# A change to a kernel

A Trainium2 kernel in raw Bass. Each change is traced through the code before it is run; then its result is given, and at the end why.

## The inputs

From the reference program:

~~~python
D_MODEL = 1024
BATCH = 1
SEQ = 256
DEPTH = 2
DEC_BATCH = 8
DEC_SEQ = 4
PAST_LEN = 1024
PAGE_SIZE = 128
HG_HEADS = 4
HG_DIM = 128
HG_WIDTH = HG_HEADS * HG_DIM
SSM_HEADS = 8
SSM_HEAD_DIM = 64
SSM_WIDTH = SSM_HEADS * SSM_HEAD_DIM
SSM_GROUPS = 2
SSM_STATE = 128
SSM_CONV = 4
SSM_CONV_DIM = SSM_WIDTH + 2 * SSM_GROUPS * SSM_STATE
ATT_WINDOWS = (128, 512, 2048)
ATT_DILATIONS = (1, 4, 16)
ATT_N_GROUPS = 3
ATT_HEADS = 4
ATT_HEAD_DIM = 64
ATT_WIDTH = ATT_HEADS * ATT_HEAD_DIM
ATT_KEYS = 128
ATT_BLOCK = 128
ATT_SCALE = ATT_HEAD_DIM ** -0.5
SCAN_CHUNK = 64
OFF_HG = 0
OFF_SSM = OFF_HG + 4 * HG_WIDTH
OFF_ATT = OFF_SSM + SSM_WIDTH + SSM_CONV_DIM + SSM_HEADS
OFF_GATE = OFF_ATT + ATT_N_GROUPS * 3 * ATT_WIDTH
N_IN = OFF_GATE + 3 * D_MODEL
D_FF = 11 * D_MODEL // 4
N_EXPERTS = 8
TOP_K = 2
D_FF_EXPERT = 7 * D_MODEL // 2
N_DENSE = (DEPTH + 1) // 2
N_MOE = DEPTH // 2
EPS = 1e-6
kernel_name = 'hybrid_hgrn2_ssd_dilated_decoder_step'
~~~

The reference program's inputs, by name, type and shape:

~~~text
x_prompt: float32 [1, 256, 1024]
x_sample: float32 [8, 4, 1024]
state_hgrn: float32 [2, 8, 4, 128, 128]
state_ssm: float32 [2, 8, 8, 64, 128]
state_conv: float32 [2, 8, 3, 1024]
cache_kv_w128: float32 [2, 8, 128, 2, 4, 64]
cache_kv_w512: float32 [2, 8, 512, 2, 4, 64]
cache_kv_w2048: float32 [2, 8, 1024, 2, 4, 64]
w_in: float32 [2, 1024, 8968]
mix_norm: float32 [2, 1024]
hgrn_lb_logits: float32 [2, 512]
hgrn_norm: float32 [2, 128]
ssm_conv_w: float32 [2, 4, 1024]
ssm_conv_b: float32 [2, 1024]
ssm_dt_bias: float32 [2, 8]
ssm_a_log: float32 [2, 8]
ssm_d: float32 [2, 8]
ssm_norm: float32 [2, 512]
att_q_norm: float32 [2, 3, 64]
att_k_norm: float32 [2, 3, 64]
w_out_hgrn: float32 [2, 512, 1024]
w_out_ssm: float32 [2, 512, 1024]
w_out_att: float32 [2, 256, 1024]
w_o: float32 [2, 1024, 1024]
ffn_norm: float32 [2, 1024]
w_ffn_up: float32 [1, 1024, 5632]
w_ffn_down: float32 [1, 2816, 1024]
w_router: float32 [1, 1024, 8]
w_moe_up: float32 [1, 8, 1024, 7168]
w_moe_down: float32 [1, 8, 3584, 1024]
~~~

## The kernel

This version passes the check below. Parts that the changes do not touch are left out, as marked.

~~~python
from contextlib import ExitStack
import concourse.bass as bass
from concourse import mybir
F32 = mybir.dt.float32
I32 = mybir.dt.int32
U32 = mybir.dt.uint32
ALU = mybir.AluOpType
ACT = mybir.ActivationFunctionType
AX = mybir.AxisListType
P = 128
D = 1024
KT = D // P
TP, DB, DS = 256, 8, 4
TS = DB * DS
T = TP + TS
DEPTH = 2
# ... lines 17 to 19 left out
TAIL = CONV - 1
NEXP = 8
# ... lines 22 to 32 left out
BLK = [(0, 128), (128, 128), (256, 32)]
LEVELS = [1, 2, 4, 8, 16, 32, 64, 128]
PADW = TAIL + TP
PADT = PADW + DB * (TAIL + DS)
CW = PADT - TAIL
SLAB = 2048
RING = 4
# ... lines 40 to 45 stand in the diff
NS_HG, NS_SSM, NS_AG, NS_OUT, NS_WO = 8, 6, 21, 5, 4
N_PROJ = 2 * (NS_HG + NS_SSM + NS_AG)
# ... lines 48 to 71 left out
def hybrid_decoder(nc, x_prompt, x_sample, state_hgrn, state_ssm, state_conv, cache_kv_w128, cache_kv_w512,
# ... lines 73 to 78 left out
    with ctx:
        def sb(name, shape, dt=F32):
            return ctx.enter_context(nc.sbuf_tensor(name, shape, dt))
        def sem(name):
            return ctx.enter_context(nc.semaphore(name))
        mem = sb("mem", [P, 18816 + 16384 + RING * SLAB])
        arena = mem[:, 0:18816]
        over = mem[:, 18816:18816 + 16384]
        ring = mem[:, 18816 + 16384:18816 + 16384 + RING * SLAB]
        slot = [ring[:, i * SLAB:(i + 1) * SLAB] for i in range(RING)]
        xT = sb("xT", [P, KT, T])
# ... lines 90 to 92 left out
        eslot = [mem[:, MOE0 + i * ESLAB:MOE0 + (i + 1) * ESLAB] for i in range(MRING)]
        def view(base, at, *shape):
            n = 1
            for s in shape:
                n *= s
            v = base[:, at:at + n]
            if len(shape) == 2:
                v = v.rearrange("p (a b) -> p a b", a=shape[0])
            elif len(shape) == 3:
                v = v.rearrange("p (a b c) -> p a b c", a=shape[0], b=shape[1])
            return v
# ... lines 104 to 156 left out
        whole = [view(arena, 4608, 9, 256), view(arena, 6912, 9, 256), view(hflat, 0, 9, 256),
                 view(arena, 11520, 9, 256), view(arena, 13824, 9, 256), view(arena, 16128, 9, 256)]
# ... lines 159 to 165 left out
        pT2 = view(arena, 9216 + 5 * P, 4, P)
        pTn = view(arena, 9216 + 9 * P, AG, P)
# ... lines 168 to 183 stand in the diff
        top = view(arena, 10008, 3, NEXP)
# ... lines 185 to 196 stand in the diff
        rounds = arena[0:1, 10832:10833].bitcast(I32)
        rstd = arena[:, 10836:10836 + T]
        assert 10836 + T <= MOE0
# ... lines 200 to 217 left out
        reset = sb("reset", [P, T])
# ... lines 219 to 225 stand in the diff
        hv = sb("hv", [SH, DEPTH, 3])
        wdt = sb("wdt", [P, KT, SH])
        dskip = sb("dskip", [P, DEPTH, 4])
# ... lines 229 to 232 left out
        bank = [ctx.enter_context(nc.psum_tensor(f"bank{i}", [P, 512], F32)) for i in range(8)]
        signals = {name: sem(name) for name in PER | FFN_PER}
        raised = dict.fromkeys(PER | FFN_PER, 0)
        def at(name, L, k=1):
            return signals[name], L * PER[name] + k
        def at_norm(name, L, which, k=1):
# ... lines 239 to 247 left out
        bank_filled = [sem(f"bank_filled{i}") for i in range(8)]
        bank_drained = [sem(f"bank_drained{i}") for i in range(8)]
        slab_in = [sem(f"slab_in{i}") for i in range(RING)]
        st_out = sem("st_out")
        ident_ready, consts_ready, vecs_in, x_in = map(sem, ("ident_ready", "consts_ready", "vecs_in", "x_in"))
        lb_ready, wdt_in, cstate_in, stored = map(sem, ("lb_ready", "wdt_in", "cstate_in", "stored"))
# ... lines 254 to 262 left out
        jobs, fills = {}, [0] * 8
        def job(key, b):
            assert key not in jobs, key
            jobs[key] = (b, fills[b])
            fills[b] += 1
# ... lines 268 to 400 left out
        for L in range(DEPTH):
            job(("vecs", L), 4)
        for L in range(DEPTH):
            job(("dskip", L), 4)
        for L in range(DEPTH):
            plan_mixer(L)
            if L == 0:
# ... lines 408 to 415 stand in the diff
        def drained(key):
            b, n = jobs[key]
            return bank_drained[b], n + 1
        def psum(key):
            return bank[jobs[key][0]]
# ... lines 421 to 462 left out
        for L in range(DEPTH):
            plan_slabs(L)
        first_slab = [0, NS_MIX + NS_DENSE]
        def slab(n, nr, w):
# ... lines 467 to 485 stand in the diff
            loop_raised[name] += 1
            return loop_signals[name], 1
        def expert(r, e):
            return r * NEXP + e
        def advance(eng, *names):
            for name in names:
                eng.sem_inc(loop_signals[name], LOOP[name])
        eslabs = []
        for part in ("A", "B"):
            steps = [(0, 2), (2, 2), (4, 2), (6, 2)] if part == "A" else [(0, 3), (3, 3), (6, 2)]
# ... lines 496 to 500 left out
        slab_here = [sem(f"slab_here{i}") for i in range(MRING)]
# ... lines 502 to 513 left out
        def _(sp):
# ... lines 515 to 524 left out
            def store(dst, src):
                sp.dma_start(dst, src).then_inc(stored, 16)
                stores[0] += 1
# ... lines 528 to 543 left out
            for L in range(DEPTH):
# ... lines 545 to 621 left out
                for g, dst in enumerate((p_kv128, p_kv512, p_kv2048)):
                    for b in range(2):
                        if g == 0 and b == 0:
                            continue
                        r = dst[L, 0].rearrange("w two h d -> w (two h d)")
                        store(r[(b * P if g else 0):(b * P if g else 0) + P, :], kvtok[:, b, g, :])
# ... lines 628 to 641 stand in the diff
                        if n >= MRING:
# ... lines 643 to 648 stand in the diff
                            w = 4 * (FA if kind[1] == "A" else FB)
# ... lines 650 to 660 stand in the diff
                sp.wait_ge(s0_in[i], 16 * 4 * DEPTH)
                sp.wait_ge(h0_in[i], 16 * 4 * DEPTH)
        @block.gpsimd
        def _(pool):
            count = [0]
            def step(ins):
                count[0] += 1
                ins.then_inc(pool_order, 1)
                pool.wait_ge(pool_order, count[0])
# ... lines 670 to 672 left out
            gp = nc.gpsimd
# ... lines 674 to 724 left out
            for L in range(DEPTH):
# ... lines 726 to 771 left out
                for m in range(KT):
                    for br in range(2):
# ... lines 774 to 779 stand in the diff
            opened = [0] * 8
            n_slab = [0]
            def open_bank(key):
                b, n = jobs[key]
                assert opened[b] == n, key
                opened[b] += 1
                if n > 0:
                    pe.wait_ge(bank_drained[b], n)
                return bank[b]
            def close_bank(ins, key):
                ins.then_inc(bank_filled[jobs[key][0]], 1)
            def put(out, lhsT, rhs, start=True, stop=True):
                return mm(out, lhsT, rhs, start=start, stop=stop, skip_group_check=True)
            def turn(out, in_):
                k, m = in_.shape
                if m == P:
                    return nc.tensor.transpose(out, in_, ident[0:k, 0:k])
                return put(out, in_, ident[0:k, 0:k])
# ... lines 798 to 836 left out
            def token_rows(key, src, blk, tiles, fourfold=True):
                t0, n = BLK[blk]
# ... lines 839 to 1279 left out
            def mixer(L):
# ... lines 1281 to 1333 left out
                        sample_heads(L, pair - 1)
# ... lines 1335 to 1340 stand in the diff
                    w = take_slab(KT, 256)
# ... lines 1342 to 1355 left out
            def router_tile(m):
                if m == 0:
                    pe.wait_ge(w_router_in, 16)
# ... lines 1359 to 1361 left out
                pe.wait_ge(router_x, m + 1)
# ... lines 1363 to 1367 left out
                pe.wait_ge(router_sq, m + 1)
# ... lines 1369 to 1373 left out
                for b, (t0, n) in enumerate(BLK):
                    key = ("htok", b, m // 4)
                    rows = open_bank(key) if m % 4 == 0 else psum(key)
# ... lines 1377 to 1379 left out
            def dense(L):
# ... lines 1381 to 1397 left out
                for m in range(KT):
                    acc = open_bank(("down", L, m))
                    for half in range(2):
                        w = take_slab(h, P)
                        for k in range(h):
                            if m == 0:
                                pe.wait_ge(*drained(("up", L, half * h + k, 1)))
# ... lines 1405 to 1417 left out
            pe.wait_ge(vecs_in, 16 * 14 * DEPTH)
            for L in range(DEPTH):
                acc = open_bank(("vecs", L))
                ins = turn(acc[:, 0:V_N], arena[0:V_N, 3 * D + P * L:3 * D + P * L + P])
                close_bank(ins, ("vecs", L))
            for L in range(DEPTH):
# ... lines 1424 to 1431 stand in the diff
                for c in range(b + 1):
                    rows = P if c < b else n
                    to = ones[0:P, 0:n] if c < b else causal[0:n, 0:n]
                    put(acc[0:n, 8 * b:8 * b + 8], to, chosen[0:rows, c, :], b == 0, False)
# ... lines 1436 to 1481 stand in the diff
                        kind, k0, nk = eslabs[n]
                        f = FA if kind[1] == "A" else FB
                        pe.wait_ge(*eslab_in(it, n))
                        w = eslab_view(n)
                        for i in range(nk):
                            k = k0 + i
                            strips = w[:, i, :].rearrange("p (j q c) -> p q j c", q=4, c=32)
# ... lines 1489 to 1495 stand in the diff
                        pe.wait_ge(*eslab_in(it, n))
                        w = eslab_view(n)
                        for i in range(4):
                            t = 4 * c + i
                            for b in range(TT):
                                for o in range(4):
                                    ins = put(bank[y_bank[b // 2]][32 * o:32 * o + 32, 256 * (b % 2):256 * (b % 2) + 256],
# ... lines 1503 to 1522 stand in the diff
                    for n in range(8, 11):
                        slab_product(n, gate_bank)
# ... lines 1525 to 1563 stand in the diff
            def step(ins):
                count[0] += 1
                ins.then_inc(act_order, 1)
                act.wait_ge(act_order, count[0])
# ... lines 1568 to 1573 left out
            def empty(ins, key):
                ins.then_inc(bank_drained[jobs[key][0]], 1)
                act.wait_ge(*drained(key))
            def fn(out, in_, f, **kw):
                return nc.scalar.activation(out, in_, f, **kw)
            def copy_out(out, key, src):
                act.wait_ge(*filled(key))
                empty(fn(out, src, ACT.Copy), key)
# ... lines 1582 to 1844 left out
            for L in range(DEPTH):
                vr = arena[:, 3 * D + P * L:3 * D + P * L + P]
                rows = [(V_MIX, mix_norm[L].rearrange("(a p) -> a p", p=P)),
# ... lines 1848 to 1866 left out
            for L in range(DEPTH):
# ... lines 1868 to 1871 left out
                empty(fn(vecs[:, L, V_SN:V_N], psum(key)[:, V_SN:V_N], ACT.Copy), key)
            for L in range(DEPTH):
# ... lines 1874 to 1884 stand in the diff
                ins.then_inc(router_sq, 1)
                act.wait_ge(router_sq, m + 1)
                if m == 5:
                    token_copies(0)
            step(fn(t_ln[:, 0:1], eps[:, :], ACT.Ln))
            key = ("sums", 0)
# ... lines 1891 to 1897 stand in the diff
            token_copies(1)
            act.wait_ge(top_apart, 1)
# ... lines 1900 to 1915 stand in the diff
                        ex, f, n = (exA, FA, done_after["gA"]) if part == "A" else (exB, FB, done_after["gB"])
                        act.wait_ge(*lat("m_slab", it, n))
# ... lines 1918 to 1938 stand in the diff
            ve = nc.vector
            def step(ins):
                count[0] += 1
                ins.then_inc(dve_order, 1)
                dve.wait_ge(dve_order, count[0])
# ... lines 1944 to 1946 left out
            def empty(ins, key):
                ins.then_inc(bank_drained[jobs[key][0]], 1)
                dve.wait_ge(*drained(key))
            def tt(out, a, b, op):
                return ve.tensor_tensor(out, a, b, op)
# ... lines 1952 to 1978 left out
            def hgrn_inputs(L):
# ... lines 1980 to 1998 left out
                dst = xpad[:, :, PADW:PADT].rearrange("p m (b c) -> p m b c", b=DB)[:, :, :, 0:TAIL]
# ... lines 2000 to 2279 left out
            def mixer(L):
# ... lines 2281 to 2343 left out
                    sample_heads(L, pair)
# ... lines 2345 to 2352 stand in the diff
                    say(tt(gates[:, m, :], gates[:, m, :], gates[:, 16 + m, :], ALU.add), "mixed_ready", L, m + 1)
                for m in range(KT):
# ... lines 2355 to 2363 left out
                    if L == DEPTH - 1:
                        g = V_FFN + m
                        ins = ve.tensor_scalar(hT[:, m, :], xT[:, m, :], vecs[:, L, g:g + 1], None, ALU.mult)
                        ins.then_inc(router_x, 1)
                        dve.wait_ge(router_x, m + 1)
# ... lines 2369 to 2484 left out
            step(tt(pick, iota[:, 0:NEXP].unsqueeze(1).unsqueeze(1).to_broadcast([P, 3, 2, NEXP]),
                    topf[:, :, 0:2].unsqueeze(3).to_broadcast([P, 3, 2, NEXP]), ALU.is_equal))
# ... lines 2487 to 2557 stand in the diff
                        ex, f, k0 = (exA, FA, 0) if part == "A" else (exB, FB, TT)
                        for b in range(TT):
                            x = ex[:, b, :]
                            dve.wait_ge(*lat("m_exp", it, k0 + b + 1))
                            sigmoid_times(x, x, bank[b][:, 0:f]).then_inc(*lup("m_gated"))
                    def hidden(part):
                        ex, f, k0 = (exA, FA, 0) if part == "A" else (exB, FB, TT)
                        dve.wait_ge(*lat("m_gated", it, k0 + TT))
                        dve.wait_ge(*lat("m_slab", it, done_after["u" + part]))
                        for b in range(TT):
                            halved(ex[:, b, :], ex[:, b, :], bank[3 + b][:, 0:f], ALU.mult).then_inc(*lup("m_hid"))
                        t0 = 0 if part == "A" else 4 * FA // P
                        for b in range(TT):
# ... lines 2571 to 2597 stand in the diff
        'cache_kv_w2048', 'w_in', 'mix_norm', 'hgrn_lb_logits', 'hgrn_norm', 'ssm_conv_w', 'ssm_conv_b',
# ... lines 2599 to 2604 left out
def kernel(**inputs):
# ... lines 2606 to 2611 left out
    for name in _INS:
        a = _np.ascontiguousarray(inputs[name])
        arrays[f"in_{name}_dram"] = a
        args.append(nc.dram_tensor(f"in_{name}_dram", a.shape, _mybir.dt.from_np(a.dtype), kind="ExternalInput").ap())
    for i, shape in enumerate(_OUTS):
        args.append(nc.dram_tensor(f"out_{i}_dram", shape, _mybir.dt.float32, kind="ExternalOutput").ap())
# ... lines 2618 to 2620 left out
~~~

## The check

Each version is built for the chip and then run in the instruction-level simulator with its race detector on. The run must end, and the outputs must be finite and agree with the reference within bounds. A version can fail by a data race, a semaphore race, a deadlock, NaN or inf, wrong values, a read of memory that it has not written, or a refusal by the build. The simulator fills memory that was never written with NaN and refuses most reads of bytes that still belong to an earlier tile.

## Change 1, to the kernel above

~~~diff
--- before.py
+++ after.py
@@ -40,6 +40,7 @@
 ESLAB = 4608
 MRING = 7
 CAP = 96
+OFF_END = 8192.0
 TT = CAP // 32
 FA, FB = 512, 384
 V_MIX, V_FFN, V_CW, V_CB, V_SN, V_HN, V_LB, V_QN, V_KN, V_N = 0, 8, 16, 48, 56, 60, 61, 65, 68, 71
@@ -168,16 +169,17 @@
         om = [view(over, 2304 + 512 * i, 2, 256) for i in range(2)]
         assert 14592 + AG * 4 * P == 16128 and NKEY + AG * P <= 1400
         qsq = yall[:, 4:8, :]
-        yrows = view(arena, 0, 3, D)
-        htok = view(arena, 6912, 3, D)
         xsq = view(arena, 4608, KT, T)
         hidT = view(arena, 0, TT, FE // P, 32)
-        PM_GAP = 10280 - 3456
-        Pm = [view(arena, 3456 + PM_GAP * i, 3, CAP) for i in range(2)]
-        Pm_pair = arena[:, 3456:3456 + 2 * PM_GAP].rearrange("p (e x) -> p e x", e=2)
-        Pc = view(arena, 3744, 3, TT, P)
-        Cm = view(arena, 4896, TT, T)
-        exB = view(arena, 5760, TT, FB)
+        hraw = view(arena, 3456, KT * CAP)
+        htok = view(arena, 6912, 3, D)
+        htokv = view(arena, 6912, 3, 4, KT * 32)
+        xrow = [xT[:, :, :].rearrange("p k t -> p (k t)")[:, D * b:D * b + D] for b in range(2)]
+        xrow.append(view(arena, 5888, D))
+        ylo = [eslot[0][:, 0:D], eslot[0][:, D:2 * D], eslot[1][:, 0:D]]
+        yhi = [eslot[0][:, 2 * D:3 * D], eslot[0][:, 3 * D:4 * D], eslot[1][:, D:2 * D]]
+        exB = view(arena, 4224, TT, FB)
+        assert 4224 + TT * FB <= 5888
         exA = view(hflat, 0, TT, FA)
         yb = view(hflat, TT * FA, TT, 256)
         lg = view(arena, 9984, 3, NEXP)
@@ -185,12 +187,16 @@
         topi = view(arena, 10032, 3, NEXP).bitcast(U32)
         topf = view(arena, 10056, 3, NEXP)
         chosen = view(arena, 10096, 3, NEXP)
-        comb = view(arena, 10120, 3, NEXP)
-        rank = view(arena, 10148, 3, NEXP)
-        rw = view(arena, 10176, 4, 3)
-        t_ln, t_rstd, t_root = (arena[:, 10192 + 4 * i:10195 + 4 * i] for i in range(3))
-        pick = view(arena, 10208, 3, 2, NEXP)
-        spread = view(arena, 10568, 3, NEXP)
+        rw = view(arena, 10120, 4, 3)
+        t_ln, t_rstd = (arena[:, 10132 + 4 * i:10135 + 4 * i] for i in range(2))
+        pick = view(arena, 10140, 3, 2, NEXP)
+        prod = view(arena, 10188, 3, 2, NEXP)
+        two = lambda i: view(arena, 10236 + 6 * i, 3, 2)
+        order2, first_slot, rank2, near, place, weight2, masked = (two(i) for i in range(7))
+        slot_row = two(7).bitcast(I32)
+        hi_7, hi_at = arena[:, 10284:10287], arena[:, 10287:10290]
+        slot_early, slot_late = arena[:, 10290:10293].bitcast(I32), arena[:, 10293:10296].bitcast(I32)
+        lo_a, lo_b = arena[:, 10296:10299], arena[:, 10299:10302]
         route = arena[:, 9984:10592]
         rcount = arena[0:1, 10764:10768]
         wr = view(arena, 10768, KT, NEXP)
@@ -219,7 +225,7 @@
         iota = sb("iota", [P, P])
         steps = sb("steps", [P, 5 * T])
         dts = steps[0:SH, :].rearrange("p (i t) -> p i t", i=5)
-        hg = [view(arena, 2688, KT, CAP), view(steps, 0, KT, CAP)]
+        hg = [view(arena, 2688, TT, KT, 32), view(steps, 0, TT, KT, 32)]
         kb_half = [v[0:64, 5:9, :] for v in whole] + [view(steps[0:64, :], 0, 4, 256), view(over[0:64, :], 1280, 4, 256)]
         vecs = sb("vecs", [P, DEPTH, V_N])
         lb = sb("lb", [P, DEPTH, 2, 4])
@@ -408,8 +414,8 @@
                 plan_dense(L)
         job(("rank", 0), 4)
         for b in range(3):
-            job(("y", b, 0), (0, 2, 0)[b])
-            job(("y", b, 1), (1, 7, 1)[b])
+            for k in range(2):
+                job(("xrow", b, k), ((5, 6), (7, 3), (0, 1))[b][k])
         def filled(key):
             b, n = jobs[key]
             return bank_filled[b], n + 1
@@ -467,19 +473,27 @@
             return slot[n % RING][:, 0:nr * w].rearrange("p (k n) -> p k n", k=nr)
         def tail4(v):
             return v.rearrange("p (b i) -> p b i", i=DS)
-        def load_rounds(eng):
+        xslots = nc.dram_tensor("xslots", (NEXP * CAP, D), F32).ap()
+        yslots = nc.dram_tensor("yslots", (NEXP * CAP, D), F32).ap()
+        def slots_of(v, e):
+            return [v[CAP * e:CAP * e + CAP, 256 * q:256 * q + 256].rearrange("(p b) c -> p b c", b=TT) for q in range(4)]
+        def load_rounds(eng, end):
             eng.wait_ge(rounds_ready, 1)
-            return eng.value_load(rounds, min_val=1, max_val=-(-T // CAP))
+            eng.reg_load(end, rounds)
         block = ctx.enter_context(nc.Block())
-        LOOP = dict(m_pick=1, m_sel=1, m_gathered=2, m_hg=4, m_turned=1, m_weights=TT, m_scattered=8, m_added=8,
-                    m_slab=21, m_exp=2 * TT, m_gated=2 * TT, m_hid=2 * TT, m_hidT=2 * TT, m_y=2)
+        LOOP = dict(m_hgT=1, m_slab=21, m_exp=2 * TT, m_gated=2 * TT, m_hid=2 * TT, m_hidT=2 * TT, m_y=2)
         loop_signals = {name: sem(name) for name in LOOP}
         loop_raised = dict.fromkeys(LOOP, 0)
-        (htok_zeroed, w_router_in, rounds_ready, rank_moved, dve_loop, top_apart, top_exp, chosen_ready, router_x,
-         router_sq, token_rstd) = map(
-            sem, ("htok_zeroed", "w_router_in", "rounds_ready", "rank_moved", "dve_loop", "top_apart", "top_exp",
-                  "chosen_ready", "router_x", "router_sq", "token_rstd"))
-        NDVE = 4 * NEXP + 7
+        (w_router_in, rounds_ready, dve_loop, top_apart, top_exp, chosen_ready, router_x, router_sq, token_rstd) = map(
+            sem, ("w_router_in", "rounds_ready", "dve_loop", "top_apart", "top_exp", "chosen_ready", "router_x",
+                  "router_sq", "token_rstd"))
+        (x_seeded, tok_half0, tok_half1, slots_ready, x_scattered, x_here, y_out, y_added, out_stored,
+         pool_step) = map(
+            sem, ("x_seeded", "tok_half0", "tok_half1", "slots_ready", "x_scattered", "x_here", "y_out", "y_added",
+                  "out_stored", "pool_step"))
+        lo_here = [sem(f"lo_here{b}") for b in range(3)]
+        hi_here = [sem(f"hi_here{b}") for b in range(3)]
+        NDVE = 9
         def lat(name, it, k):
             return loop_signals[name], (it + 1) * LOOP[name] + k
         def lup(name):
@@ -628,14 +642,18 @@
                 for g, dst in enumerate((s_kv128, s_kv512, s_kv2048)):
                     store(dst[L].rearrange("b i two h d -> (b i) (two h d)"), kvtok[0:TS, 2, g, :])
                 kv_out[L] = stores[0]
+                if L == 0:
+                    for i in range(3):
+                        sp.dma_start(xslots[TP * i:TP * i + TP, :], x_prompt[0]).then_inc(x_seeded, 16)
+                    sp.dma_start(yslots[CAP * (NEXP - 1):CAP * NEXP, :], x_prompt[0, 0:CAP, :]).then_inc(x_seeded, 16)
             weights_until(len(slabs) - 1)
             sp.wait_ge(*filled(("oT", DEPTH - 1)))
             sp.dma_start(wr, w_router[0].rearrange("(k p) e -> p k e", p=P)).then_inc(w_router_in, 16)
             weights_until(len(slabs))
             up_v = w_moe_up[0].rearrange("e (k p) n -> p e k n", p=P)
             down_v = w_moe_down[0].rearrange("e (k p) n -> p e k n", p=P)
-            nr = load_rounds(sp)
-            with sp.Fori(0, nr) as r:
+            end = sp.alloc_register("sp_rounds")
+            with sp.Fori(0, end) as r:
                 for e in range(NEXP):
                     it = expert(r, e)
                     for n, (kind, k0, nk) in enumerate(eslabs):
@@ -643,6 +661,8 @@
                             sp.wait_ge(*eslab_used(it, n - MRING))
                         else:
                             sp.wait_ge(*eslab_used(it - 1, n - MRING + len(eslabs)))
+                        if e == 0 and n == 4:
+                            sp.wait_ge(x_scattered, 96 * (r + 1))
                         if kind == "d":
                             src = down_v[:, e, k0:k0 + nk, :]
                         else:
@@ -650,11 +670,12 @@
                             col0 = (FE if kind[0] == "u" else 0) + (0 if kind[1] == "A" else 4 * FA)
                             src = up_v[:, e, k0:k0 + nk, col0:col0 + w]
                         sp.dma_start(eslab_view(n), src).then_inc(slab_here[n % MRING], 16)
-            for b, (t0, n) in enumerate(BLK):
-                dst = y_prompt[0, t0:t0 + n, :] if t0 < TP else y_sample.rearrange("b i d -> (b i) d")
-                for k in range(2):
-                    sp.wait_ge(*drained(("y", b, k)))
-                store(dst, yrows[0:n, b, :])
+                    if e == 1:
+                        load_rounds(sp, end)
+                for b, (t0, n) in enumerate(BLK):
+                    dst = y_prompt[0, t0:t0 + n, :] if t0 < TP else y_sample.rearrange("b i d -> (b i) d")
+                    sp.wait_ge(y_added, 6 * r + 4 + b)
+                    sp.dma_start(dst, xrow[b][0:n, :]).then_inc(out_stored, 16)
             sp.wait_ge(stored, 16 * stores[0])
             sp.wait_ge(st_out, 16 * 2 * DEPTH)
             for i in range(2):
@@ -774,6 +795,40 @@
                         pool.wait_ge(*drained(("out", L, br, m)))
                     say(gp.tensor_tensor(gates[:, m, :], gates[:, m, :], gates[:, 8 + m, :], ALU.add),
                         "two_summed", L, m + 1)
+            def put_rows(dst, slots, src):
+                return gp.indirect_dma_start(dst, bass.IndirectOffsetOnAxis(ap=slots, axis=0), src, None,
+                                             bounds_check=last_row, oob_is_err=False)
+            def get_rows(dst, slots, src):
+                return gp.indirect_dma_start(dst, None, src, bass.IndirectOffsetOnAxis(ap=slots, axis=0),
+                                             bounds_check=last_row, oob_is_err=False)
+            pool.wait_ge(token_rstd, 1)
+            pool.wait_ge(tok_half0, 3)
+            for b, (t0, n) in enumerate(BLK):
+                half = htokv[0:n, b, :, 0:P]
+                step(gp.tensor_tensor(half, half, t_rstd[0:n, b:b + 1].unsqueeze(2).to_broadcast([n, 4, P]), ALU.mult))
+            pool.wait_ge(tok_half1, 3)
+            pool.wait_ge(x_seeded, 64)
+            last_row = pool.alloc_register("last_row")
+            pool.reg_mov(last_row, NEXP * CAP - 1)
+            end = pool.alloc_register("pool_rounds")
+            with pool.Fori(0, end) as r:
+                pool.wait_ge(slots_ready, r + 1)
+                pool.sem_inc(pool_step, 1)
+                for b, (t0, n) in enumerate(BLK):
+                    for k in range(2):
+                        put_rows(xslots, slot_row[0:n, b, k:k + 1], htok[0:n, b, :]).then_inc(x_scattered, 16)
+                load_rounds(pool, end)
+                last = expert(r, NEXP - 1)
+                pool.wait_ge(y_out, 64 * last)
+                pool.wait_ge(*lat("m_slab", last, 16))
+                pool.sem_inc(pool_step, 1)
+                for b, (t0, n) in enumerate(BLK):
+                    get_rows(ylo[b][0:n, :], slot_row[0:n, b, 0:1], yslots).then_inc(lo_here[b], 16)
+                    get_rows(yhi[b][0:n, :], slot_early[0:n, b:b + 1], yslots).then_inc(hi_here[b], 16)
+                pool.wait_ge(y_out, 64 * last + 64)
+                pool.sem_inc(pool_step, 1)
+                for b, (t0, n) in enumerate(BLK):
+                    get_rows(yhi[b][0:n, :], slot_late[0:n, b:b + 1], yslots).then_inc(hi_here[b], 16)
         @block.tensor
         def _(pe):
             mm = nc.tensor.matmul
@@ -1335,6 +1390,8 @@
                 sample_heads(L, 3)
                 pe.wait_ge(*drained(("att_o", L, 1)))
                 pe.wait_ge(*drained(("oT", L)))
+                if L == DEPTH - 1:
+                    pe.sem_inc(loop_signals["m_slab"], 16)
                 n_slab[0] += 4
                 proj_slab(L, [("out", L, 2, m) for m in range(KT)], 2, yall[:, 8:10, :])
                 for s in range(NS_WO):
@@ -1424,8 +1481,17 @@
                 mixer(L)
                 if L == 0:
                     dense(L)
+            def turn_rows(b):
+                t0, n = BLK[b]
+                for k in range(2):
+                    acc = open_bank(("xrow", b, k))
+                    for i in range(4):
+                        ins = turn(acc[0:n, P * i:P * i + P], xT[:, 4 * k + i, t0:t0 + n])
+                    close_bank(ins, ("xrow", b, k))
             pe.wait_ge(*drained(("wo", 1, KT - 1)))
-            advance(pe, "m_slab")
+            pe.sem_inc(loop_signals["m_slab"], LOOP["m_slab"] - 16)
+            turn_rows(0)
+            turn_rows(1)
             acc = open_bank(("rank", 0))
             pe.wait_ge(chosen_ready, 1)
             for b, (t0, n) in enumerate(BLK):
@@ -1436,46 +1502,15 @@
             for b, (t0, n) in enumerate(BLK):
                 ins = put(acc[0:1, 32:32 + NEXP], ones[0:n, 0:1], chosen[0:n, b, :], False, b == 2)
             close_bank(ins, ("rank", 0))
-            for k in range(6):
-                pe.wait_ge(*drained(("htok", k // 2, k % 2)))
+            turn_rows(2)
+            for b in range(3):
+                for k in range(2):
+                    pe.wait_ge(*drained(("xrow", b, k)))
+            pe.wait_ge(*drained(("htok", 2, 1)))
             pe.wait_ge(*drained(("rank", 0)))
-            advance(pe, "m_gathered", "m_turned", "m_scattered")
             gate_bank, up_bank, y_bank = (0, 1, 2), (3, 4, 5), (6, 7)
-            nr = load_rounds(pe)
-            def gather(it, banks, m0):
-                for i in range(2 * len(banks)):
-                    m = m0 + i
-                    acc = bank[banks[i // 2]][:, 2 * CAP * (i % 2):2 * CAP * (i % 2) + 2 * CAP]
-                    for b in range(3):
-                        ins = put(acc.rearrange("p (e c) -> p e c", e=2), htok[:, b, P * m:P * m + P],
-                                  Pm_pair[:, :, CAP * b:CAP * b + CAP], b == 0, b == 2)
-                    if i % 2:
-                        ins.then_inc(*lup("m_gathered"))
-            def gather_most(it):
-                pe.wait_ge(*lat("m_pick", it, 2))
-                pe.wait_ge(*lat("m_gated", it, 0))
-                gather(it, (0, 1, 2), 0)
-            def gather_rest(it):
-                pe.wait_ge(*lat("m_hg", it, 2))
-                gather(it, (0,), 6)
-            scatter_bank = up_bank + y_bank[0:1]
-            def scatter(it, j):
-                if j == 0:
-                    pe.wait_ge(*lat("m_weights", it, TT))
-                    pe.wait_ge(*lat("m_hid", it, 2 * TT))
-                    pe.wait_ge(*lat("m_y", it, 2))
-                for b in range(TT):
-                    for q in range(4):
-                        if j == 1 and b == 0:
-                            pe.wait_ge(*lat("m_added", it, q + 1))
-                        r = slice(32 * q, 32 * q + 32)
-                        ins = put(bank[scatter_bank[q]][:, 0:T], yb[r, b, P * j:P * j + P], Cm[r, b, :],
-                                  b == 0, b == TT - 1)
-                        if b == TT - 1:
-                            ins.then_inc(*lup("m_scattered"))
-            with pe.Fori(0, nr) as r:
-                gather_most(expert(r, 0))
-                gather_rest(expert(r, 0))
+            end = pe.alloc_register("pe_rounds")
+            with pe.Fori(0, end) as r:
                 for e in range(NEXP):
                     it = expert(r, e)
                     def slab_product(n, out):
@@ -1489,7 +1524,7 @@
                             for b in range(TT):
                                 for q in range(4):
                                     acc = bank[out[b]][32 * q:32 * q + 32, 0:f].rearrange("t (j c) -> t j c", c=32)
-                                    ins = put(acc, hg[e % 2][:, k, 32 * b:32 * b + 32], strips[:, q], k == 0, k == KT - 1)
+                                    ins = put(acc, hg[e % 2][:, b, k, :], strips[:, q], k == 0, k == KT - 1)
                         ins.then_inc(*lup("m_slab"))
                     def slab_down(n):
                         c = eslabs[n][1] // 4
@@ -1503,20 +1538,11 @@
                                               hidT[:, b, t, :], w[:, i, 256 * o:256 * o + 256],
                                               t == 0 and b % 2 == 0, t == 27)
                         ins.then_inc(*lup("m_slab"))
-                    if e % 2 == 0:
-                        pe.wait_ge(*lat("m_hg", it, 8))
+                    pe.wait_ge(*lat("m_hgT", it, 1))
+                    pe.wait_ge(*lat("m_gated", it - 1, 2 * TT))
                     for n in range(4):
                         slab_product(n, gate_bank)
-                        if n < 2 and e > 0:
-                            scatter(it - 1, n)
-                        if n == 2:
-                            pe.wait_ge(*lat("m_sel", it, 1))
-                            for b in range(TT):
-                                pe.wait_ge(*lat("m_added", it - 1, 5 + b))
-                                for tb, (t0, nt) in enumerate(BLK):
-                                    ins = turn(bank[up_bank[b]][:, t0:t0 + nt], Pc[0:nt, tb, b, :])
-                            ins.then_inc(*lup("m_turned"))
-                    pe.wait_ge(*lat("m_weights", it, TT))
+                    pe.wait_ge(*lat("m_hid", it - 1, 2 * TT))
                     for n in range(4, 8):
                         slab_product(n, up_bank)
                     pe.wait_ge(*lat("m_gated", it, TT))
@@ -1525,39 +1551,14 @@
                     pe.wait_ge(*lat("m_hid", it, TT))
                     for n in range(11, 14):
                         slab_product(n, up_bank)
-                    pe.wait_ge(*lat("m_added", it - 1, 8))
+                    pe.wait_ge(*lat("m_y", it - 1, 2))
                     pe.wait_ge(*lat("m_hidT", it, TT))
                     for n in range(14, 21):
                         slab_down(n)
-                        if n == 15 and e % 2 and e < NEXP - 1:
-                            gather_most(it + 1)
-                        if n == 18 and e % 2 and e < NEXP - 1:
-                            gather_rest(it + 1)
                         if n == 17:
                             pe.wait_ge(*lat("m_hidT", it, 2 * TT))
-                last = expert(r, NEXP - 1)
-                scatter(last, 0)
-                scatter(last, 1)
-            def turn_out(b, tiles):
-                t0, n = BLK[b]
-                for m in tiles:
-                    c = P * (m % 4)
-                    ins = turn(psum(("y", b, m // 4))[0:n, c:c + P], xT[:, m, t0:t0 + n])
-                    if m == 3:
-                        close_bank(ins, ("y", b, 0))
-                if tiles[-1] == KT - 1:
-                    close_bank(ins, ("y", b, 1))
-            pe.wait_ge(*lat("m_added", expert(nr - 1, NEXP - 1), 4))
-            for b in range(2):
-                for k in range(2):
-                    open_bank(("y", b, k))
-                turn_out(b, range(0, KT, 2))
-            pe.wait_ge(*lat("m_added", expert(nr - 1, NEXP - 1), 8))
-            for b in range(2):
-                turn_out(b, range(1, KT, 2))
-            for k in range(2):
-                open_bank(("y", 2, k))
-            turn_out(2, range(KT))
+                    if e == 0:
+                        load_rounds(pe, end)
         @block.scalar
         def _(act):
             count = [0]
@@ -1874,11 +1875,21 @@
                 mixer(L)
                 if L == 0:
                     dense(L)
-            act.wait_ge(htok_zeroed, 1)
             def token_copies(half):
                 for b, (t0, n) in enumerate(BLK):
                     key = ("htok", b, half)
-                    copy_out(htok[0:n, b, 512 * half:512 * half + 512], key, psum(key)[0:n, :])
+                    act.wait_ge(*filled(key))
+                    out = htokv[0:n, b, :, P * half:P * half + P].rearrange("t g (k f) -> t k g f", k=4)
+                    src = psum(key)[0:n, :].rearrange("t (k g f) -> t k g f", k=4, g=4)
+                    if half:
+                        ins = fn(out, src, ACT.Copy, scale=t_rstd[0:n, b:b + 1])
+                        ins.then_inc(tok_half1, 1)
+                        act.wait_ge(tok_half1, b + 1)
+                    else:
+                        ins = fn(out, src, ACT.Copy)
+                        ins.then_inc(tok_half0, 1)
+                        act.wait_ge(tok_half0, b + 1)
+                    act.sem_inc(bank_drained[jobs[key][0]], 1)
             for m in range(KT):
                 act.wait_ge(*drained(("wo", 1, m)))
                 ins = fn(xsq[:, m, :], xT[:, m, :], ACT.Square)
@@ -1891,7 +1902,6 @@
             act.wait_ge(*filled(key))
             step(fn(t_ln[:, 0:2], psum(key)[:, 0:2], ACT.Ln, scale=1.0 / D, bias=eps[:, :]))
             empty(fn(t_ln[0:TS, 2:3], psum(key)[0:TS, 2:3], ACT.Ln, scale=1.0 / D, bias=eps[0:TS, :]), key)
-            step(fn(t_root, t_ln, ACT.Exp, scale=0.5))
             ins = fn(t_rstd, t_ln, ACT.Exp, scale=-0.5)
             ins.then_inc(token_rstd, 1)
             act.wait_ge(token_rstd, 1)
@@ -1900,16 +1910,23 @@
             ins = fn(rw[:, 0, :], rw[:, 0, :], ACT.Exp)
             ins.then_inc(top_exp, 1)
             act.wait_ge(top_exp, 1)
-            advance(act, "m_hg", "m_exp", "m_y")
-            nr = load_rounds(act)
-            def gathered_out(it):
-                for i in range(4):
-                    act.wait_ge(*lat("m_gathered", it, i + 1))
-                    src = bank[i % 3][:, 0:4 * CAP].rearrange("p (m e c) -> p m e c", m=2, e=2)
-                    for x in range(2):
-                        fn(hg[x][:, 2 * i:2 * i + 2, :], src[:, :, x, :], ACT.Copy).then_inc(*lup("m_hg"))
-            with act.Fori(0, nr) as r:
-                gathered_out(expert(r, 0))
+            act.wait_ge(*filled(("xrow", 2, 1)))
+            for b, (t0, n) in enumerate(BLK):
+                for k in range(2):
+                    key = ("xrow", b, k)
+                    copy_out(xrow[b][0:n, 512 * k:512 * k + 512], key, psum(key)[0:n, :])
+            advance(act, "m_exp", "m_y")
+            end = act.alloc_register("act_rounds")
+            def load_rows(e):
+                for q, src in enumerate(slots_of(xslots, e)):
+                    act.dma_start(hraw[32 * q:32 * q + 32, :].rearrange("p (b c) -> p b c", b=TT), src).then_inc(x_here, 16)
+            def store_rows(e):
+                for q, dst in enumerate(slots_of(yslots, e)):
+                    act.dma_start(dst, yb[32 * q:32 * q + 32, :, :]).then_inc(y_out, 16)
+            with act.Fori(0, end) as r:
+                act.wait_ge(x_scattered, 96 * (r + 1))
+                act.wait_ge(*lat("m_hgT", expert(r, 0) - 1, 1))
+                load_rows(0)
                 for e in range(NEXP):
                     it = expert(r, e)
                     def gate_exp(part):
@@ -1918,21 +1935,20 @@
                         act.wait_ge(*lat("m_hidT", it - 1, TT if part == "A" else 2 * TT))
                         for b in range(TT):
                             fn(ex[:, b, :], bank[b][:, 0:f], ACT.Tanh, scale=0.5).then_inc(*lup("m_exp"))
-                    act.wait_ge(*lat("m_turned", it, 1))
-                    for b in range(TT):
-                        fn(Cm[:, b, :], bank[3 + b][:, 0:T], ACT.Copy).then_inc(*lup("m_weights"))
+                    if e < NEXP - 1:
+                        act.wait_ge(*lat("m_hgT", it, 1))
+                        load_rows(e + 1)
                     gate_exp("A")
                     gate_exp("B")
-                    if e % 2 and e < NEXP - 1:
-                        gathered_out(it + 1)
-                    act.wait_ge(*lat("m_scattered", it - 1, 8))
+                    if e == 0:
+                        load_rounds(act, end)
                     act.wait_ge(*lat("m_slab", it, done_after["d"]))
                     yf = yb.rearrange("p b n -> p (b n)")
                     fn(yf[:, 0:512], bank[6][:, :], ACT.Copy).then_inc(*lup("m_y"))
                     fn(yf[:, 512:768], bank[7][:, 0:256], ACT.Copy).then_inc(*lup("m_y"))
-            for b, (t0, n) in enumerate(BLK):
-                key = ("y", b, 0)
-                copy_out(yrows[0:n, b, 0:512], key, psum(key)[0:n, :])
+                    act.wait_ge(*lat("m_y", it, 2))
+                    store_rows(e)
+                    act.wait_ge(y_out, 64 * it + 64)
         @block.vector
         def _(dve):
             count = [0]
@@ -2345,8 +2361,6 @@
                 sample_output(L)
                 if L == DEPTH - 1:
                     step(ve.memset(route, 0.0))
-                    ve.memset(htok[:, 2, :], 0.0).then_inc(htok_zeroed, 1)
-                    dve.wait_ge(htok_zeroed, 1)
                 for m in range(KT):
                     gated(2, m)
                     dve.wait_ge(*at("two_summed", L, m + 1))
@@ -2487,71 +2501,73 @@
             ins = tt(chosen, pick[:, :, 0, :], pick[:, :, 1, :], ALU.add)
             ins.then_inc(chosen_ready, 1)
             dve.wait_ge(chosen_ready, 1)
+            step(tt(order2[:, :, 0], topf[:, :, 0], topf[:, :, 1], ALU.min))
+            step(tt(order2[:, :, 1], topf[:, :, 0], topf[:, :, 1], ALU.max))
+            step(tt(pick, iota[:, 0:NEXP].unsqueeze(1).unsqueeze(1).to_broadcast([P, 3, 2, NEXP]),
+                    order2.unsqueeze(3).to_broadcast([P, 3, 2, NEXP]), ALU.is_equal))
+            step(ve.tensor_scalar(first_slot, order2, float(CAP), OFF_END - 1, ALU.mult, ALU.add))
+            step(ve.tensor_scalar(hi_7, order2[:, :, 1], float(NEXP - 1), OFF_END, ALU.is_equal, ALU.mult))
             e1, den, p1, p2 = (rw[:, i, :] for i in range(4))
             step(tt(e1, top[:, :, 1], top[:, :, 0], ALU.subtract))
             dve.wait_ge(token_rstd, 1)
             ins = tt(e1, e1, t_rstd, ALU.mult)
             ins.then_inc(top_apart, 1)
             dve.wait_ge(top_apart, 1)
-            for i in range(2):
-                step(ve.memset(Pm[i][:, 2, :], 0.0))
+            def to_slots(step, done):
+                step(ve.tensor_scalar(near, rank2, 1.0, None, ALU.is_ge))
+                step(ve.scalar_tensor_tensor(near, rank2, float(CAP), near, ALU.is_le, ALU.mult))
+                step(tt(place, rank2, first_slot, ALU.add))
+                step(ve.scalar_tensor_tensor(slot_row, near, -OFF_END, place, ALU.mult, ALU.add))
+                step(tt(hi_at, place[:, :, 1], hi_7, ALU.add))
+                step(ve.scalar_tensor_tensor(slot_early, near[:, :, 1], -OFF_END, hi_at, ALU.mult, ALU.add))
+                step(ve.scalar_tensor_tensor(hi_at, place[:, :, 1], OFF_END, hi_7, ALU.add, ALU.subtract))
+                ins = ve.scalar_tensor_tensor(slot_late, near[:, :, 1], -OFF_END, hi_at, ALU.mult, ALU.add)
+                ins.then_inc(slots_ready, 1)
+                dve.wait_ge(slots_ready, done)
             key = ("rank", 0)
             dve.wait_ge(*filled(key))
-            step(tt(rank[:, 0:2, :], psum(key)[:, 0:16].rearrange("p (b e) -> p b e", b=2), chosen[:, 0:2, :], ALU.mult))
-            step(tt(rank[0:TS, 2, :], psum(key)[0:TS, 16:24], chosen[0:TS, 2, :], ALU.mult))
+            step(tt(prod[:, 0:2], psum(key)[:, 0:16].rearrange("p (b e) -> p b e", b=2).unsqueeze(2)
+                    .to_broadcast([P, 2, 2, NEXP]), pick[:, 0:2], ALU.mult))
+            step(tt(prod[0:TS, 2], psum(key)[0:TS, 16:24].unsqueeze(1).to_broadcast([TS, 2, NEXP]), pick[0:TS, 2], ALU.mult))
+            step(ve.tensor_reduce(rank2, prod, AX.X, ALU.add))
+            to_slots(step, 1)
             empty(ve.tensor_reduce(rcount[:, 0:1], psum(key)[0:1, 32:32 + NEXP], AX.X, ALU.max), key)
             step(ve.tensor_scalar(rcount[:, 1:2], rcount[:, 0:1], float(CAP), 1.0, ALU.is_gt, ALU.add))
             step(ve.scalar_tensor_tensor(rcount[:, 2:3], rcount[:, 0:1], 2.0 * CAP, rcount[:, 1:2], ALU.is_gt, ALU.add))
             ins = ve.tensor_copy(rounds, rcount[:, 2:3])
             ins.then_inc(rounds_ready, 1)
             dve.wait_ge(rounds_ready, 1)
-            advance(dve, "m_pick", "m_sel", "m_weights", "m_gated", "m_hid", "m_hidT", "m_added")
-            nr = load_rounds(dve)
-            def add_scattered(it):
-                for j in range(2):
-                    for q in range(4):
-                        m = 2 * q + j
-                        dve.wait_ge(*lat("m_scattered", it, 4 * j + q + 1))
-                        tt(xT[:, m, :], xT[:, m, :], bank[3 + q][:, 0:T], ALU.add).then_inc(*lup("m_added"))
-            with dve.Fori(0, nr) as r:
+            dve.wait_ge(top_exp, 1)
+            step(ve.tensor_scalar(den, e1, 1.0, None, ALU.add))
+            step(ve.reciprocal(p1, den))
+            step(tt(p2, p1, e1, ALU.mult))
+            step(tt(lo_a, topf[:, :, 0], topf[:, :, 1], ALU.is_lt))
+            step(tt(lo_b, topf[:, :, 0], topf[:, :, 1], ALU.is_gt))
+            step(tt(e1, lo_a, p1, ALU.mult))
+            step(tt(den, lo_b, p2, ALU.mult))
+            step(tt(weight2[:, :, 0], e1, den, ALU.add))
+            step(tt(e1, lo_b, p1, ALU.mult))
+            step(tt(den, lo_a, p2, ALU.mult))
+            step(tt(weight2[:, :, 1], e1, den, ALU.add))
+            for b in range(3):
+                dve.wait_ge(*drained(("xrow", b, 1)))
+            advance(dve, "m_hgT", "m_gated", "m_hid", "m_hidT")
+            end = dve.alloc_register("dve_rounds")
+            def add_expert(r, b, k, rows):
+                n = BLK[b][1]
+                ve.scalar_tensor_tensor(xrow[b][0:n, :], rows[b][0:n, :], masked[0:n, b, k:k + 1], xrow[b][0:n, :],
+                                        ALU.mult, ALU.add).then_inc(y_added, 1)
+            with dve.Fori(0, end) as r:
                 order = [0]
                 def lstep(ins):
                     order[0] += 1
                     ins.then_inc(dve_loop, 1)
                     dve.wait_ge(dve_loop, r * NDVE + order[0])
-                def weights():
-                    dve.wait_ge(top_exp, 1)
-                    lstep(ve.tensor_scalar(den, e1, 1.0, None, ALU.add))
-                    lstep(ve.reciprocal(den, den))
-                    lstep(tt(p1, den, t_root, ALU.mult))
-                    lstep(tt(p2, p1, e1, ALU.mult))
-                    lstep(tt(comb, pick[:, :, 0, :], p1.unsqueeze(2).to_broadcast([P, 3, NEXP]), ALU.mult))
-                    lstep(tt(spread, pick[:, :, 1, :], p2.unsqueeze(2).to_broadcast([P, 3, NEXP]), ALU.mult))
-                    lstep(tt(comb, comb, spread, ALU.add))
-                def pick_slots(it, e):
-                    for b, (t0, n) in enumerate(BLK):
-                        ins = ve.tensor_scalar(Pm[e % 2][0:n, b, :], iota[0:n, 1:CAP + 1], rank[0:n, b, e:e + 1],
-                                               t_rstd[0:n, b:b + 1], ALU.is_equal, ALU.mult)
-                        if b < 2:
-                            lstep(ins)
-                    ins.then_inc(*lup("m_pick"))
-                    dve.wait_ge(*lat("m_pick", it, 1))
-                def pick_pair(it, e):
-                    dve.wait_ge(*lat("m_gathered", it - 1, 2))
-                    pick_slots(it, e)
-                    pick_slots(it + 1, e + 1)
-                def weigh_slots(it, e):
-                    dve.wait_ge(*lat("m_turned", it - 1, 1))
-                    for b, (t0, n) in enumerate(BLK):
-                        ins = ve.tensor_scalar(Pc[0:n, b, :, :].rearrange("p b (q t) -> p b q t", q=4),
-                                               Pm[e % 2][0:n, b, :].rearrange("p (b t) -> p b t", b=TT).unsqueeze(2)
-                                               .to_broadcast([n, TT, 4, 32]), comb[0:n, b, e:e + 1], None, ALU.mult)
-                        if b < 2:
-                            lstep(ins)
-                    ins.then_inc(*lup("m_sel"))
-                pick_pair(expert(r, 0), 0)
-                weights()
-                weigh_slots(expert(r, 0), 0)
+                def turn_expert(it, e):
+                    dve.wait_ge(x_here, 64 * (it + 1))
+                    ve.transpose(hg[e % 2].rearrange("p b k t -> p (b k t)"), hraw).then_inc(*lup("m_hgT"))
+                turn_expert(expert(r, 0), 0)
+                lstep(tt(masked, weight2, near, ALU.mult))
                 for e in range(NEXP):
                     it = expert(r, e)
                     def gate(part):
@@ -2571,27 +2587,25 @@
                             dve.wait_ge(*lat("m_hid", it, k0 + b + 1))
                             ve.transpose(hidT[:, b, t0:t0 + f // 32, :].rearrange("p j t -> p (j t)"), ex[:, b, :]
                                          ).then_inc(*lup("m_hidT"))
-                    if e > 0:
-                        add_scattered(it - 1)
                     gate("A")
-                    if e % 2 and e < NEXP - 1:
-                        pick_pair(it + 1, e + 1)
                     if e < NEXP - 1:
-                        weigh_slots(it + 1, e + 1)
+                        turn_expert(it + 1, e + 1)
                     hidden("A")
                     gate("B")
                     hidden("B")
+                    if e == 0:
+                        load_rounds(dve, end)
+                for b in range(3):
+                    dve.wait_ge(lo_here[b], 16 * (r + 1))
+                    add_expert(r, b, 0, ylo)
+                for b in range(3):
+                    dve.wait_ge(hi_here[b], 32 * (r + 1))
+                    dve.wait_ge(y_added, 6 * r + b + 1)
+                    add_expert(r, b, 1, yhi)
+                lstep(ve.tensor_scalar(rank2, rank2, float(-CAP), None, ALU.add))
+                to_slots(lstep, r + 2)
+                dve.wait_ge(out_stored, 48 * (r + 1))
                 assert order[0] == NDVE, order
-                add_scattered(expert(r, NEXP - 1))
-                dve.wait_ge(*lat("m_sel", expert(r, NEXP - 1), 1))
-                for b, (t0, n) in enumerate(BLK):
-                    ve.tensor_scalar(rank[0:n, b, :], rank[0:n, b, :], float(-CAP), None, ALU.add
-                                     ).then_inc(rank_moved, 1)
-                dve.wait_ge(rank_moved, r * 3 + 3)
-            for b, (t0, n) in enumerate(BLK):
-                key = ("y", b, 1)
-                dve.wait_ge(*filled(key))
-                empty(ve.tensor_copy(yrows[0:n, b, 512:1024], psum(key)[0:n, :]), key)
         assert raised == {k: DEPTH * v for k, v in PER.items()} | FFN_PER, raised
         assert loop_raised == {k: NEXP * v for k, v in LOOP.items()}, loop_raised
 _INS = ['x_prompt', 'x_sample', 'state_hgrn', 'state_ssm', 'state_conv', 'cache_kv_w128', 'cache_kv_w512',
~~~

### Trace

1. The diff, in order.
- Constants and views: `OFF_END`; `hraw` 3456–4224, `exB` 4224–5376, `xrow[2]` 5888–6912, `ylo`/`yhi` in `eslot[0]`/`eslot[1]`, new routing scratch at 10120–10302; `hg` becomes [TT, KT, 32].
- Jobs: the `xrow` jobs replace the `y` jobs, on banks (5,6), (7,3), (0,1).
- DRAM `xslots`, `yslots`; `load_rounds` loads a register inside the loop; new semaphores; `NDVE = 9`.
- sync: seeds, an `x_scattered` wait, output stores inside the loop.
- gpsimd: scatter and three sets of gathers.
- PE: an early `sem_inc` of 16 on `m_slab`; `turn_rows`; the gather and scatter matmuls go.
- ACT: permuted `htok` copies, `xrow` copies, `load_rows`/`store_rows`.
- DVE: slot arithmetic, weights, `turn_expert`, `add_expert`.

2. Is the feature permutation right? `htokv[0:n, b, :, P*half:...]` viewed "t g (k f) -> t k g f" puts feature 512·half+128k+32g+f at column 256g+128·half+32k+f. `slots_of` splits columns by 256q and rows as (p b), so `hraw[32q+p, b, c]` holds slot 3p+b, column 256q+c. The 32×32 transpose of 24 blocks gives `hg[32q+c', b, k, p]` = column 256q+32k+c', that is feature 128k+32q+c'. That matches weight tile k on partition 32q+c'. On the way back, `yb[32q+p, b, c]` goes to row 3p+b and column 256q+c, natural order. It agrees.

3. Scaling. Half 1 is scaled by `t_rstd` on ACT after `token_rstd`. Half 0 is copied raw, and gpsimd multiplies it after `token_rstd` and `tok_half0` ≥ 3. The halves are disjoint columns, and each `step` waits before the scatter. The old `t_root` factor only cancelled rstd inside the picking matrix, so its removal is consistent.

4. Slot numbers. `place` = rank+96e+8191; with `near` = 1, `slot_row` = rank−1+96e, range 0–767, and `last_row` = 767. With `near` = 0, place is at least 8191−287, out of bounds, skipped. If the higher expert is 7, `hi_7` = 8192, so `slot_early` stays at or above 8191 and `slot_late` is the real row; otherwise the reverse. The float sums are far below 2^24. `rank2` sits in the route region zeroed by `memset(route)`, so unused rows of block 2 are written. The last view ends at 10302, below 10592.

5. Weights: `lo_a`·p1+`lo_b`·p2 goes to the lower expert and the swap to the higher, matching `order2`. `masked` = weight2·near is computed per round before `near` is recomputed. A masked row of `ylo` holds old slab floats times zero. Are they written and finite? Down slabs 14 and 15 fill 4·1024 floats of `eslot[0]` and `eslot[1]`; the views need 4096 and 2048. Yes.

6. May the gathers overwrite slabs still in use? `lat("m_slab", last, 16)` covers slabs 0..15, and slots 0 and 1 hold slabs 14 and 15. No later slab of that expert uses them (16..20 use slots 2..6). Next round, sync refills slot 0 only after `y_added` 6r+6. Closed.

7. Counts. `m_hgT`: advance 1, `lat(it,1)` = it+2, reached after the turn of expert it. `x_here` 64(it+1): four DMAs of 16. `load_rows(e+1)` waits `m_hgT`, so `hraw` is free. `x_scattered` 96 = six DMAs. `y_out` 64 per expert, and ACT waits for it before `yb` is rewritten. `lsteps`: `masked`, `rank2`, seven in `to_slots` = 9 = `NDVE`. `slots_ready`: 1, then r+2. `y_added`: six per round; DVE waits 6r+b+1 before the second add, sync 6r+4+b before the store. `out_stored` 48(r+1). `m_slab`: 16+5 = 21.

8. Banks. PE waits `m_gated` of it−1 before banks 0–2, `m_hid` of it−1 before 3–5, `m_y` of it−1 before 6–7. The `drained(("xrow", ...))` waits cover ACT's reads. `hg[(e+1)%2]` is rewritten after `gate("A")` of it, whose exp follows PE's gate products, hence after all products of it−1.

9. `xrow[0]` and `xrow[1]` overwrite `xT`. ACT waits `filled(("xrow", 2, 1))`, the last of PE's transposes, and MATMULs complete in order by the Trainium skill's tensor page. `xrow[2]` overlaps `xsq`, whose PE reads precede those transposes. Closed.

10. The early 16 on `m_slab` admits sync's slabs 0 and 1 (thresholds 15, 16) into `eslot[0]` and `eslot[1]` before wo ends. PE still reads `yall[:, 8:10, :]` afterwards. `MOE0` and `yall` stand in lines left out; whether they overlap is not visible. The `drained` waits before the increment finish the attention banks, and only two slots are released, which fits a chosen boundary.

11. Late and early gathers both write `yhi[b]`, and gpsimd does not wait on `hi_here` between them. The Trainium skill's DMA page says one queue does not order two DMAs. Do the bytes collide? Early skips rows whose higher expert is 7, late skips all others, so the rows written are disjoint. DVE waits for 32(r+1), both. Likewise the early gather reads `yslots` while ACT stores expert 7's rows, but it touches only rows below 672: it skips rows whose higher expert is 7, and the lower expert is never 7. The seed of the last 96 rows gives those bytes a value. This closes by actual bytes; a detector that takes the whole access pattern would object.

12. Loop bounds: `end` is loaded inside the body. A loop that tests at entry would read an unset register. The consistent pattern on all five engines fits a body that always runs once; the printed lines do not show it. The least round count is 1, so one run is correct.

13. Deadlock: gpsimd's scatter needs `slots_ready`, seeds and htok, none after it. sync's wait at n == 4 depends only on those. ACT's last store of a round does not need gpsimd's gathers of that round; DVE's adds need the gathers, and the late gathers need that store. No cycle appears.

14. Arithmetic, counts and waits agree. The riskiest access is the pair of unordered gathers into `yhi[b]`, closed by the disjoint `slot_early`/`slot_late` rows; next is the early slab release. The forecast is a pass, with a data race as the main alternative.

Verdict before the run: it passes the check (chance of passing: 66 in 100).

### Result

The version failed with a data race.

~~~text
RaceCondition: Single-core race (core 0)
WRITE(mem) without proper synchronization with prior op WRITE(mem) that updates hi_here0 to 16, but this WRITE only waited on hi_here0 >= 0. Both are SDMA packets (numbered per (queue, engine) ring, over the whole run, in the order their producers registered them): prior is packets on SWDGE queue 0 (qPoolDynamic) engines 0,1,2,3,4,5,6,7,8,9,10,11,12,13,14,15 (#7 on engine 0); current is packets on SWDGE queue 0 (qPoolDynamic) engines 0,1,2,3,4,5,6,7,8,9,10,11,12,13,14,15 (#12 on engine 0): same ring (engine 0), but no packet from #7 up to (not including) #12 carries DMB or WB, and a bit on the [cut]
Prior Instruction I-1754 :  PL DMACopy out=[dt.float32@mem_set+13184:[[43392, 128], [1, 1024]]] in=[dt.float32@yslots_set:[[1024, 768], [1, 1024]], dt.int32@mem_set+10290:[[43392, 128], [1, 1]], R[Pool_last_row]] queue=qPoolDynamic mode=Copy oob_is_err=False cce_op=AluOpType.bypass single_packet=False ant_dge_precooked=False  update:S[hi_here0]+=16
Current Instruction I-1763 :  PL DMACopy out=[dt.float32@mem_set+13184:[[43392, 128], [1, 1024]]] in=[dt.float32@yslots_set:[[1024, 768], [1, 1024]], dt.int32@mem_set+10293:[[43392, 128], [1, 1]], R[Pool_last_row]] queue=qPoolDynamic mode=Copy oob_is_err=False cce_op=AluOpType.bypass single_packet=False ant_dge_precooked=False  update:S[hi_here0]+=16
~~~

## Trying a fix

Step 11 names this pair, then closes it on disjoint rows: I-1754 (`slot_early`, #7) and I-1763 (`slot_late`, #12) both write `yhi[0]` at mem+13184, with `hi_here0` only waited on at 0. The late gathers need `hi_here[b]` at 32r+16, in all three blocks.

~~~diff
--- before.py
+++ after.py
@@ -827,4 +827,6 @@
                     get_rows(yhi[b][0:n, :], slot_early[0:n, b:b + 1], yslots).then_inc(hi_here[b], 16)
                 pool.wait_ge(y_out, 64 * last + 64)
+                for b in range(3):
+                    pool.wait_ge(hi_here[b], 32 * r + 16)
                 pool.sem_inc(pool_step, 1)
                 for b, (t0, n) in enumerate(BLK):
~~~

Each round raises `hi_here[b]` by 16 early and 16 late, so 32r+16 is exactly the early gather's completion, and the late increment is ordered after the wait. The early gathers need nothing that comes later, so no deadlock arises. The run passed expert 7's stores before stopping, which makes an objection to the early reads of `yslots` unlikely. The adds from `yhi`, output stores and further rounds remain untried. Chance of passing: 82 in 100.

The patched version passed the check.

The run confirms that the wait closes the reported pair and causes no deadlock; the patched version was not run on a chip. The order is real, and 32r+16 is the exact count. It gives up the overlap of early and late gathers, and makes each late gather wait for all three early ones, where its own block's would do. Nothing printed shows how many rounds the check ran. The six scatters into `xslots` also have no wait between them; their run-time offsets pick distinct rows of the destination, and the version with them unchanged passed.

## Why change 1 failed

The rule that decides the case is in the Trainium skill's DMA page: within one queue of one engine a later write is not ordered after an earlier write, nothing is ordered across engines, and only the full semaphore count says that the data has landed. For a gather, whose destination is a plain tile, the check seems to apply it to the whole destination pattern, not to the rows left after the out-of-bounds offsets are skipped. It raised no such objection to the scatters into `xslots`.

Before the change there was no such pair: expert outputs were scattered by matmuls into PSUM, and `m_scattered` and `m_added` ordered each bank's write and read.

A chip would likely have been unharmed by the missing wait (not run), provided a skipped row writes nothing. The patched version relies on that too, since a late gather that wrote its skipped rows would spoil the early ones.

The trace in hindsight. Step 11 went wrong. It found the exact pair, cited the right page and noted that "a detector that takes the whole access pattern would object", yet closed the suspicion "by actual bytes". Its forecast rested, without support, on the check seeing which destination rows a gather skips. Step 14 then ranked the pair as closed.

Step 11's other remark, early gathers reading `yslots` while expert 7's rows are stored, stands unchanged in the patched version, which passed; the check evidently did not hold the whole source pattern of those reads against the stores. Step 10's open overlap is also unchanged there. The counts of step 7 that the printed lines show hold, among them 9 steps for `NDVE` and 21 for `m_slab`.

To carry over. When a change splits one gather into two indirect DMAs with the same destination tile, look for a wait on the first one's full semaphore count before the second. Destination rows kept apart only because out-of-bounds offsets are skipped do not satisfy a race check that compares the gathers' whole destination patterns, even where the bytes written are disjoint.
